# A change to a kernel

A Trainium2 kernel in raw Bass. Each change is traced through the code before it is run; then its result is given, and at the end why.

## The inputs

From the reference program:

~~~python
D_MODEL = 2048
BATCH = 1
SEQ = 256
DEPTH = 2
N_A = DEPTH // 2
N_B = DEPTH - N_A
DA_HEADS = 8
DA_HEAD_DIM = 128
DA_ROT = DA_HEAD_DIM // 4
DA_QKV = 3 * DA_HEADS * 2 * DA_HEAD_DIM
MLA_HEADS = 16
Q_LORA = 384
KV_LORA = 512
QK_NOPE = 128
QK_ROPE = 64
V_DIM = 128
D_FF = 4 * D_MODEL
ROPE_THETA = 500000.0
Q_BLOCK = 128
NORM_EPS = 1e-6
SUBLN_EPS = 1e-5
kernel_name = "yoco_diffattn_mla_hybrid"
_drawn_inputs = setup_inputs
def setup_inputs(seed: int = 0) -> dict:
    key = jax.random.key(seed)
    ks = jax.random.split(key, 24)
    f32 = jnp.float32
    def w(k, shape, fan_in):
        return jax.random.normal(k, shape, f32) * (fan_in ** -0.5)
    def gain(k, shape):
        return 1.0 + 0.02 * jax.random.normal(k, shape, f32)
    return {
        "x": jax.random.normal(ks[0], (BATCH, SEQ, D_MODEL), f32),
        "positions": jnp.broadcast_to(jnp.arange(SEQ, dtype=jnp.int32), (BATCH, SEQ)),
        "a_norm_g": gain(ks[1], (N_A, D_MODEL)),
        "a_w_qkv": w(ks[2], (N_A, D_MODEL, DA_QKV), D_MODEL),
        "a_lambda": 0.1 * jax.random.normal(ks[3], (N_A, 4, DA_HEAD_DIM), f32),
        "a_subln_g": gain(ks[4], (N_A, 2 * DA_HEAD_DIM)),
        "a_w_o": w(ks[5], (N_A, DA_HEADS * 2 * DA_HEAD_DIM, D_MODEL), DA_HEADS * 2 * DA_HEAD_DIM),
        "kv_in_norm_g": gain(ks[6], (D_MODEL,)),
        "w_dkv": w(ks[7], (D_MODEL, KV_LORA + QK_ROPE), D_MODEL),
        "kv_norm_g": gain(ks[8], (KV_LORA,)),
        "w_ukv": w(ks[9], (KV_LORA, MLA_HEADS * (QK_NOPE + V_DIM)), KV_LORA),
        "b_norm_g": gain(ks[10], (N_B, D_MODEL)),
        "b_w_dq": w(ks[11], (N_B, D_MODEL, Q_LORA), D_MODEL),
        "b_q_norm_g": gain(ks[12], (N_B, Q_LORA)),
        "b_w_uq": w(ks[13], (N_B, Q_LORA, MLA_HEADS * (QK_NOPE + QK_ROPE)), Q_LORA),
        "b_w_o": w(ks[14], (N_B, MLA_HEADS * V_DIM, D_MODEL), MLA_HEADS * V_DIM),
        "mlp_norm_g": gain(ks[15], (DEPTH, D_MODEL)),
        "w_up": w(ks[16], (DEPTH, D_MODEL, D_FF), D_MODEL),
        "w_down": w(ks[17], (DEPTH, D_FF, D_MODEL), D_FF),
        "final_norm_g": gain(ks[18], (D_MODEL,)),
    }
def setup_inputs(seed=0):
    import zlib
    import numpy as np
    out = dict(_drawn_inputs(seed))
    spreads = {}
    factors = {'a_subln_g': 4.101,
     'kv_in_norm_g': 8.0,
     'kv_norm_g': 8.0,
     'b_norm_g': 8.0,
     'b_q_norm_g': 8.0,
     'mlp_norm_g': 2.714,
     'final_norm_g': 2.868}
    for name, (base, spread) in spreads.items():
        noise = np.random.default_rng([zlib.crc32(name.encode()), seed]).standard_normal(out[name].shape)
        drawn = base * np.exp(spread * noise) if base else spread * noise
        out[name] = __import__('jax').numpy.asarray(drawn.astype(out[name].dtype))
    for name, factor in factors.items():
        out[name] = (out[name] * factor).astype(out[name].dtype)
    return out
~~~

## The kernel

This version passes the check below. Parts that the changes do not touch are left out, as marked.

~~~python
from contextlib import ExitStack
import concourse.bass as bass
import numpy as np
from concourse import mybir
F32 = mybir.dt.float32
F32R = mybir.dt.float32r
I32 = mybir.dt.int32
ALU = mybir.AluOpType
ACT = mybir.ActivationFunctionType
AX = mybir.AxisListType
P = 128
SEQ, D = 256, 2048
TT = SEQ // P
KC = D // P
NB = 512
DFF = 4 * D
DA_HEADS, DA_DIM, DA_ROT = 8, 128, 32
MLA_HEADS, Q_LORA, KV_LORA, NOPE, ROPE, VDIM = 16, 384, 512, 128, 64, 128
THETA = 500000.0
EPS, SUB_EPS = 1e-6, 1e-5
# ... lines 21 to 25 left out
DA_PAIRS = DA_HEADS // 2
QUARTERS = DFF // D
JB = D // NB
MLA_PAIRS = MLA_HEADS // 2
B_QKV = 0
B_WO = B_QKV + 3 * DA_PAIRS
B_MLP = [B_WO + JB, 0]
# ... lines 33 to 36 left out
B_MLP[1] = B_BWO + JB
B_END = B_MLP[1] + 2 * JB * QUARTERS
U_UP, U_QUARTER = JB, JB + JB // 2
# ... lines 40 to 46 left out
V_INIT, V_WO, V_MLP0, V_BWO, V_MLP1 = 0, 4, 8, 12, 16
# ... lines 48 to 56 left out
def rope_frequencies():
    a = np.float32(THETA) ** (-np.arange(0, DA_ROT, 2, dtype=np.float32) / np.float32(DA_ROT))
    b = np.float32(THETA) ** (-np.arange(0, ROPE, 2, dtype=np.float32) / np.float32(ROPE))
    return np.tile(np.concatenate([a, b]).astype(np.float32)[None], (P, 1))
def trunk(nc, x, positions, a_norm_g, a_w_qkv, a_lambda, a_subln_g, a_w_o, kv_in_norm_g, w_dkv, kv_norm_g,
# ... lines 62 to 70 left out
    out_tok = out[0].rearrange("(t p) n -> p t n", p=P)
    with ExitStack() as ctx:
        def sb(name, shape, dt=F32):
            return ctx.enter_context(nc.sbuf_tensor(name, shape, dt))
        def psum(name, shape):
            return ctx.enter_context(nc.psum_tensor(name, shape, F32))
        def sem(name):
            return ctx.enter_context(nc.semaphore(name))
        xs = sb("xs", [P, TT, D])
        opA = sb("opA", [P, KC, 2, SEQ], F32R)
        opB = sb("opB", [P, KC, 2, SEQ], F32R)
        raw = sb("raw", [P, 4, 4, NB])
        whi = sb("whi", [P, 8, NB], F32R)
        wlo = sb("wlo", [P, 8, NB], F32R)
        stage = sb("stage", [P, TT, NB])
        kv_sb = sb("kv_sb", [P, 2, TT, NB])
# ... lines 87 to 96 left out
        junk = sb("junk", [P, 2, NB])
# ... lines 98 to 104 left out
        cosB, sinB = sb("cosB", [P, TT, ROPE]), sb("sinB", [P, TT, ROPE])
        lam_s = sb("lam_s", [P, 8])
        neg_half = sb("neg_half", [P, 4])
        xss = sb("xss", [P, 5, TT, JB])
# ... lines 109 to 114 stand in the diff
        nmax = sb("nmax", [P, 4, TT])
        bias = sb("bias", [P, 4, TT])
        rowsum = sb("rowsum", [P, 4, TT])
        rinv = sb("rinv", [P, 4, TT])
        rneg = sb("rneg", [P, 4, TT])
        oss = sb("oss", [P, 4])
        oms = sb("oms", [P, 4])
        ors = sb("ors", [P, 4])
# ... lines 123 to 128 stand in the diff
        gain_rows = up_sb[0:G_END, 0, 0, 0:P]
        sq = sq_sb[:].rearrange("p (h f t) -> p h f t", h=2, f=2)
        whi_up = whi[:].rearrange("p (s c) (a n) -> p s (c a) n", s=4, a=2)
        wlo_up = wlo[:].rearrange("p (s c) (a n) -> p s (c a) n", s=4, a=2)
# ... lines 133 to 140 left out
        acc = [psum(f"acc{s}", [P, 2, NB]) for s in range(2)]
        side = [psum(f"side{i}", [P, NB]) for i in range(4)]
        raw_ready = [sem(f"raw_ready{r}") for r in range(4)]
        first_ready = sem("first_ready")
        dq_ready = [sem(f"dq_ready{r}") for r in range(4)]
        x_in = [sem(f"x_in{j}") for j in range(JB)]
        small_in = sem("small_in")
# ... lines 148 to 153 stand in the diff
        gains_ready = sem("gains_ready")
        trig_step = sem("trig_step")
        tables_ready = sem("tables_ready")
        lam_step = sem("lam_step")
        hi_ready = sem("hi_ready")
# ... lines 159 to 170 stand in the diff
        qkT_done = sem("qkT_done")
        qkT_ready = sem("qkT_ready")
        scores_done = sem("scores_done")
        masked = sem("masked")
# ... lines 175 to 199 left out
        latT_done = sem("latT_done")
        latT_hi = sem("latT_hi")
        latT_lo = sem("latT_lo")
# ... lines 203 to 208 stand in the diff
        def _(sp):
            def quad(b, r, src, first=False):
                if not first:
                    sp.wait_ge(lo_ready, 8 * b + 2 * r - 6)
                sp.dma_start(raw[:, r, 0:src.shape[1], 0:src.shape[2]], src).then_inc(raw_ready[r], 16)
# ... lines 214 to 216 left out
            def whole_up(b, w, col):
                for r in range(4):
                    sp.wait_ge(lo_ready, 8 * b + 2 * r - 6)
                    sp.dma_start(raw[:, r].rearrange("p c (a n) -> p (c a) n", a=2),
                                 w[:, 8 * (r % 2):8 * (r % 2) + 8, bass.ds(col + SEQ * (r // 2), SEQ)]).then_inc(raw_ready[r], 16)
            def qkv(p, first):
                if first:
                    sp.dma_start(gain_rows_a, a_norm_g[0].rearrange("(c p) -> c p", p=P)).then_inc(gain_a_in, 16)
                    def small_loads():
                        sp.dma_start(pos_i[:], positions.rearrange("a (t p) -> p (a t)", p=P),
                                      allow_slow_non_contiguous=True).then_inc(small_in, 16)
                        sp.dma_start(invf[:], freqs).then_inc(small_in, 16)
                        sp.dma_start(lam_rows, a_lambda.rearrange("a r n -> (a r n)").partition_broadcast(P).rearrange(
                            "p (r n) -> p r n", r=4)).then_inc(small_in, 16)
                        for row, g in ((G_MLP[0], mlp_norm_g[0]), (G_MLP[1], mlp_norm_g[1]), (G_KVIN, kv_in_norm_g),
                                       (G_B, b_norm_g[0]), (G_KV, kv_norm_g), (G_Q, b_q_norm_g[0]), (G_SUB, a_subln_g[0])):
                            n = g.shape[0] // P
                            sp.dma_start(gain_rows[row - KC:row - KC + n, :], g.rearrange("(c p) -> c p", p=P)).then_inc(gains_in, 16)
                    for j in range(JB):
                        sp.dma_start(xs[:, :, NB * j:NB * j + NB], x_tok[:, :, NB * j:NB * j + NB]).then_inc(x_in[j], 16)
                        if j == JB - 1:
                            small_loads()
                        if j == 0:
                            sp.dma_start(raw[:, 0, 0:2, :], W_QKV[:, 0:2, 0:NB]).then_inc(first_ready, 16)
                            sp.dma_start(raw[:, 0, 2:4, :], W_QKV[:, 2:4, 0:NB]).then_inc(raw_ready[0], 16)
# ... lines 242 to 245 left out
                whole(B_QKV + 3 * p + 1, W_QKV, NB * p + D)
                whole(B_QKV + 3 * p + 2, W_QKV, NB * p + 2 * D)
            qkv(0, True)
            with sp.Fori(1, DA_PAIRS) as p:
                qkv(p, False)
            with sp.Fori(0, JB) as j:
                whole(B_WO + j, W_O, NB * j)
            def mlp(l):
                with sp.Fori(0, QUARTERS) as q:
                    with sp.Fori(0, JB) as j:
                        whole_up(B_MLP[l] + 2 * JB * q + j, W_UP[l], D * q + NB * j)
                    with sp.Fori(0, JB) as j:
                        whole(B_MLP[l] + 2 * JB * q + JB + j, W_DOWN[l], NB * j, row=KC * q)
            mlp(0)
            whole(B_DKV, W_DKV, 0)
            for r in range(4):
                quad(B_RQ, r, W_DKV[:, 4 * r:4 * r + 4, KV_LORA:KV_LORA + ROPE])
                sp.dma_start(raw[:, r, :, ROPE:ROPE + Q_LORA], W_DQ[:, 4 * r:4 * r + 4, :]).then_inc(dq_ready[r], 16)
            with sp.Fori(0, MLA_PAIRS // 2) as g:
                for u in range(2):
                    quad(B_MLA + g, 2 * u, W_UKV[:, :, bass.ds(2 * NB * g + NB * u, NB)])
                    quad(B_MLA + g, 2 * u + 1, W_UQ[:, :, bass.ds(2 * Q_LORA * g + Q_LORA * u, Q_LORA)])
# ... lines 268 to 278 stand in the diff
            nc.gpsimd.memset(ident[:], 0.0).then_inc(const_ready, 1)
            nc.gpsimd.memset(mask[:], 0.0).then_inc(const_ready, 1)
            pool.wait_ge(const_ready, 3)
            nc.gpsimd.affine_select(out=ident[:], in_=ident[:], compare_op=ALU.not_equal, fill=1.0, base=0,
# ... lines 283 to 288 left out
            def stream_scale(t):
                pool.wait_ge(xstat, 2 * t + 2)
                nc.gpsimd.tensor_tensor(rs[:, t, :], xms2[:, t, :], neg_half[:, 0:TT], ALU.pow).then_inc(rs_ready, 1)
            def sub_norm(p):
                pool.wait_ge(oms_ready, p + 1)
                nc.gpsimd.tensor_tensor(ors[:], oms[:], neg_half[:], ALU.pow).then_inc(ors_ready, 1)
            stream_scale(0)
            with pool.Fori(0, DA_PAIRS) as p:
                sub_norm(p)
            stream_scale(2)
# ... lines 299 to 305 stand in the diff
            def wait_bank(s, uses, bank):
                if not (isinstance(uses, int) and uses == 0):
                    pe.wait_ge(drained[s], 2 * uses - 1 + bank)
            def half_tok(b, hf, s, op, n=NB, chunks=2, first=False, last=False, uses=0, urgent=False):
                pe.wait_ge(lo_ready, 8 * b + hf + 1)
                place = 2 * (hf % 4)
                order = [(c, t) for c in range(chunks) for t in range(TT)]
                if urgent and (first or last):
                    order = [(c, t) for t in range(TT) for c in range(chunks)]
                for c, t in order:
                    if first and c == 0:
                        wait_bank(s, uses, t)
                    a_hi, a_lo = (op[c][i][:, P * t:P * t + P] for i in range(2))
                    w_hi, w_lo = whi[:, place + c, 0:n], wlo[:, place + c, 0:n]
                    o = acc[s][:, t, 0:n]
                    mm(o, a_hi, w_hi, start=first and c == 0, stop=False)
                    mm(o, a_hi, w_lo, start=False, stop=False)
                    done = mm(o, a_lo, w_hi, start=False, stop=last and c == chunks - 1)
                    if urgent and last and t == 0 and c == chunks - 1:
                        done.then_inc(bank0_done, 1)
                done.then_inc(pe_halves, 1)
            def chunks_of(buf, c0, n=2):
                return [[buf[:, c0 + c, i, :] for i in range(2)] for c in range(n)]
            def block_tok(b, s, uses, buf, n=NB, ready=None, aside=None, urgent=False):
                for hf in range(8):
                    if ready:
                        ready(hf)
                    half_tok(b, hf, s, chunks_of(buf, 2 * hf), n, first=hf == 0, last=hf == 7, uses=uses,
                             urgent=urgent)
                    if aside and hf in aside:
                        aside[hf]()
            def block_feat(b, uses, ready=None, aside=None):
                for h in range(2):
                    a = acc[1 - h]
                    for g in range(4):
# ... lines 341 to 344 left out
                        for c, f in tiles:
                            if g == 0 and c == 0:
                                wait_bank(1 - h, uses[1 - h], f)
                            mm(a[:, f, :], whi_up[:, g, c, P * f:P * f + P], opA[:, 4 * g + c, :, :],
                               start=g == 0 and c == 0, stop=False, skip_group_check=True)
                        pe.wait_ge(lo_ready, 8 * b + 4 * h + g + 1)
# ... lines 351 to 356 left out
            def transpose_x(v, s=None, uses=None):
                if s is not None:
                    pe.wait_ge(drained[s], 2 * uses)
# ... lines 360 to 409 left out
            def da_values(p, v_drained, banks_read=None):
# ... lines 411 to 413 left out
                for h in range(2):
                    pe.wait_ge(attnT_ready, 2 * p + h + 1)
                    cols = slice(2 * DA_DIM * h, 2 * DA_DIM * (h + 1))
# ... lines 417 to 428 left out
            def opA_ready(first):
                return lambda hf: pe.wait_ge(xT_lo, 4 * (first + hf // 2) + 4)
            def qkv(p, first):
                b = B_QKV + 3 * p
                prev = None if first else p - 1
                if first:
                    block_tok(b, 0, 0, opA, urgent=True, ready=opA_ready(V_INIT), aside={
                        0: lambda: transpose_x_in(1), 1: lambda: transpose_x_in(2), 3: lambda: transpose_x_in(3)})
                else:
                    block_tok(b, 0, 2 * p, opA, urgent=True)
                block_tok(b + 1, 1, p, opA, urgent=True, aside={0: transpose_gains, 5: lambda: transpose_qk(2 * p, 0)} if first else {
# ... lines 440 to 442 left out
                aside = {3: lambda: transpose_qk(2 * p + 1, 2), 5: lambda: da_scores(p, first)}
                if not first:
                    aside[1] = lambda: transpose_o(prev)
                block_tok(b + 2, 0, 2 * p + 1, opA, urgent=True, aside=aside)
# ... lines 447 to 450 left out
            block_tok(B_WO, 1, U_WO[1], opB, ready=lambda hf: pe.wait_ge(opB_lo, 2 * hf + 2), aside={
# ... lines 452 to 454 left out
            def out_proj(b0, uses, v0):
                for j in range(1, JB):
                    s, ps = (j + 1) % 2, j % 2
# ... lines 458 to 463 stand in the diff
                    return [u[s] + U_QUARTER * q + j for s in range(2)]
                def up(q):
                    with pe.Fori(0, JB) as j:
                        block_feat(B_MLP[l] + 2 * JB * q + j, up_uses(q, j))
                def hidden_ready(q):
                    return lambda hf: pe.wait_ge(hid_lo, 2 * JB * (QUARTERS * l + q) + hf + 1)
                for j in range(JB):
                    block_feat(B_MLP[l] + j, up_uses(0, j), ready=None if j else opA_ready(v_in), aside={} if j else {
                        0: lambda: transpose_x(v_in + JB - 1, 0, u[0])})
                with pe.Fori(0, QUARTERS - 1) as q:
                    with pe.Fori(0, JB // 2) as i:
                        for k in range(2):
                            block_tok(B_MLP[l] + 2 * JB * q + JB + 2 * i + k, 1 - k, u[1 - k] + U_QUARTER * q + U_UP + i, opB,
                                      ready=hidden_ready(q))
                    up(q + 1)
# ... lines 479 to 489 stand in the diff
                pe.wait_ge(xT_lo, 4 * (V_MLP0 + JB))
                for k in range(2):
                    for cc in range(2):
# ... lines 493 to 496 left out
            block_tok(B_DKV, 1, U_DKV[1], opA, ready=opA_ready(V_MLP0), aside={
                1: lambda: transpose_x(V_MLP0 + JB - 1, 0, U_DKV[0])})
            block_tok(B_RQ, 0, U_DKV[0], opA, n=ROPE + Q_LORA, aside={2: transpose_ckv})
            def transpose_cq():
                pe.wait_ge(drained[0], 2 * (U_DKV[0] + 1))
                for c in range(3):
                    for t in range(TT):
                        bank, col = (side[3], SEQ * c) if c < 2 else (side[2], SEQ)
                        tr(bank[:, col + P * t:col + P * t + P], kv_sb[:, 1, t, ROPE + P * c:ROPE + P * c + P], ident[:])
# ... lines 506 to 509 left out
            ckvT = chunks_of(opB, 12, 4)
            cqT = chunks_of(opA, 0, 3)
# ... lines 512 to 514 left out
            def half_kv(b, hf, op, first, uses):
                pe.wait_ge(lo_ready, 8 * b + hf + 1)
                place = 2 * (hf % 4)
                for c in range(2):
                    w_hi, w_lo = (w[:, place + c, :].rearrange("p (h a n) -> p h a n", h=2, a=2) for w in (whi, wlo))
                    c_hi, c_lo = op[c]
                    start, end = first and c == 0, not first and c == 1
                    if start:
                        wait_bank(1, uses, 0)
# ... lines 524 to 528 left out
                    if start:
                        wait_bank(1, uses, 1)
                    for t in range(TT):
                        o = acc[1][:, 1, SEQ * t:SEQ * t + SEQ].rearrange("p (h n) -> p h n", h=2)
                        a_hi, a_lo = (v[:, P * t:P * t + P] for v in (c_hi, c_lo))
# ... lines 534 to 609 left out
        def _(act):
            fn = nc.scalar.activation
            def split(b, hf, kind=None):
# ... lines 613 to 622 left out
                if kind in ("dkv", "rq"):
                    for c in range(2):
                        k = 4 * r + c0 + c
                        parts = [(0, NB, G_KVIN)] if kind == "dkv" else [(0, ROPE, G_KVIN), (ROPE, ROPE + Q_LORA, G_B)]
                        for n0, n1, g in parts:
                            done = fn(whi[:, place + c, n0:n1], raw[:, r, c0 + c, n0:n1], ACT.Copy,
                                      scale=gains[:, g + k:g + k + 1])
# ... lines 630 to 641 left out
            def used(b):
                act.wait_ge(pe_halves, 8 * b + 8)
            def x_squares(v, s, uses):
                j = v % JB
                for t in range(TT):
                    act.wait_ge(drained[s], 2 * uses + t - 1)
                    act.wait_ge(xsq, 2 * v + t - 1)
                    fn(junk[:, t, :], xs[:, t, NB * j:NB * j + NB], ACT.Square,
                       accum_out=xss[:, v // JB, t, j:j + 1]).then_inc(xsq, 1)
# ... lines 651 to 659 left out
            def start_tables():
# ... lines 661 to 663 left out
                for tab, k, f0, n, s0, s1 in tables:
                    fn(tab[:, :, 0:n], trig[:, k, :, f0:f0 + n], ACT.Sin, scale=s0)
                    fn(tab[:, :, n:2 * n], trig[:, k, :, f0:f0 + n], ACT.Sin, scale=s1).then_inc(tables_ready, 1)
                act.wait_ge(lam_step, 2)
                fn(lam_s[:, 2:4], lam_s[:, 0:2], ACT.Exp).then_inc(lam_step, 1)
            def start_squares(groups):
                for v in groups:
                    act.wait_ge(x_in[v], 16)
                    for t in range(TT):
                        if v:
                            act.wait_ge(xsq, 2 * v + t - 1)
                        fn(junk[:, t, :], xs[:, t, NB * v:NB * v + NB], ACT.Square,
                           accum_out=xss[:, 0, t, v:v + 1]).then_inc(xsq, 1)
# ... lines 677 to 684 left out
            def drain_scaled(b, s, dst, scale, n=NB):
                act.wait_ge(bank0_done, b + 1)
                for t in range(TT):
                    if t:
                        used(b)
                    fn(dst(t), acc[s][:, t, 0:n], ACT.Copy, scale=scale(t)).then_inc(drained[s], 1)
            def drain_qkv(b, s, dst, i=None):
                act.wait_ge(rs_ready, 1)
                if i is not None and not (isinstance(i, int) and i == 0):
                    act.wait_ge(qkT_done, i)
                drain_scaled(b, s, lambda t: dst[:, t, :], lambda t: rs[:, 0, t:t + 1])
            def copy_qkT(i, dst, b0):
                act.wait_ge(qkT_done, i + 1)
                for k in range(2):
                    fn(dst[:, 2 * k:2 * k + 2, :], side[b0 + k][:].rearrange("p (h t) -> p h t", h=2),
                       ACT.Copy).then_inc(qkT_ready, 1)
# ... lines 701 to 707 left out
            def copy_attnT(heads_before, b0):
                for h in range(2):
                    act.wait_ge(attnT_done, heads_before + h + 1)
                    fn(attnT[:, h, :], side[b0 + h][:, 0:KEYS], ACT.Copy).then_inc(attnT_ready, 1)
            def o_squares(p):
                for h in range(2):
                    act.wait_ge(pv_done, 2 * p + h + 1)
                    for t in range(TT):
                        done = fn(junk[:, h, SEQ * t:SEQ * t + SEQ], side[h][:, SEQ * t:SEQ * t + SEQ], ACT.Square,
                                  accum_out=oss[:, 2 * h + t:2 * h + t + 1])
                done.then_inc(oss_ready, 1)
            def o_scale(p):
                act.wait_ge(ors_ready, p + 1)
                for t in range(TT):
                    done = fn(o_sb[:, 1, t, :], side[1][:, SEQ * t:SEQ * t + SEQ], ACT.Copy,
                              scale=ors[:, 2 + t:3 + t])
                done.then_inc(o_ready[1], 1)
            def o_hi(p):
                for h in range(2):
                    act.wait_ge(oT_done, 2 * p + h + 1)
                    for e in range(2):
                        fn(opB[:, bass.ds(4 * p + 2 * h + e, 1), 0, :], side[h][:, SEQ * e:SEQ * e + SEQ].unsqueeze(1),
                           ACT.Copy, scale=gains[:, G_SUB + e:G_SUB + e + 1]).then_inc(opB_hi, 1)
            def qkv(p, first):
# ... lines 732 to 749 left out
                drain_qkv(b + 2, 0, kv_sb[:, 0])
# ... lines 751 to 760 left out
            def out_proj(b0, uses, v0, gain):
                x_squares(v0, 1, uses[1] + 1)
                for j in range(1, JB):
                    s = (j + 1) % 2
                    body(b0 + j, {4: lambda: x_hi(v0 + j - 1, gain)})
                    x_squares(v0 + j, s, uses[s] + j // 2 + 1)
            out_proj(B_WO, U_WO, V_WO, G_MLP[0])
            def mlp(l, v_in, v_out, nxt, squares_from):
                u = U_MLP[l]
                def cross_terms(b, h):
                    act.wait_ge(pe_halves, 8 * b + 4 * h + 4)
                    fn(up_sb[:, 0], acc[1 - h][:, :, SEQ:2 * SEQ], ACT.Copy).then_inc(cross_done, 1)
                def hid_hi_part(t, j, h):
                    act.wait_ge(sq_done, 2 * t + h + 1)
                    fn(opB[:, bass.ds(4 * j + 2 * h, 2), 0, :], sq[:, h], ACT.Copy).then_inc(hid_hi, 1)
                def up_block(q, j, asides=None):
                    b, t = B_MLP[l] + 2 * JB * q + j, JB * (QUARTERS * l + q) + j
# ... lines 778 to 785 left out
                with act.Fori(0, QUARTERS - 1) as q:
                    with act.Fori(0, JB) as j:
                        body(B_MLP[l] + 2 * JB * q + JB + j)
# ... lines 789 to 791 left out
                for j in range(JB):
                    s = (j + 1) % 2
                    asides = {}
                    if v_out is not None and j:
                        asides[4] = lambda: x_hi(v_out + j - 1, None)
                    if l == 1 and j == JB - 1:
                        for hf in range(3, 8):
# ... lines 799 to 805 stand in the diff
                used(b)
                for t in range(TT):
                    fn(dst[:, t, 0:n], acc[s][:, t, 0:n], ACT.Copy, scale=rs[:, 2, t:t + 1]).then_inc(drained[s], 1)
                for t in range(TT):
# ... lines 810 to 812 left out
                    fn(junk[:, t, 0:n - c0], dst[:, t, c0:n], ACT.Square,
                       accum_out=lss[:, k, t:t + 1]).then_inc(lat_ss, 1)
            def ckv_scaled():
                act.wait_ge(lat_rs, 1)
                for t in range(TT):
                    fn(stage[:, t, :], stage[:, t, :], ACT.Copy, scale=lrs[:, 0, t:t + 1]).then_inc(ckv_ready, 1)
            def latent_hi(buf, c0, n, bank, gain, done_at):
                act.wait_ge(latT_done, done_at)
                for c in range(n):
                    b, col = bank(c)
                    fn(buf[:, c0 + c, 0, :], b[:, col:col + SEQ], ACT.Copy,
                       scale=gains[:, gain + c:gain + c + 1]).then_inc(latT_hi, 1)
            body(B_DKV, {4: lambda: x_hi(V_MLP0 + JB - 1, None)}, kind="dkv", nxt="rq")
            latent(0, B_DKV, 1, stage, KV_LORA, 0)
            body(B_RQ, {3: ckv_scaled, 5: lambda: latent_hi(opB, 12, 4, lambda c: (side[c // 2], SEQ * (c % 2)), G_KV, 2)},
                 kind="rq", nxt="mla")
            latent(1, B_RQ, 0, kv_sb[:, 1], ROPE + Q_LORA, ROPE)
            act.wait_ge(latT_done, 3)
            act.wait_ge(krz_clear, 1)
            for h in range(2):
                half = slice(ROPE * h, ROPE * h + ROPE)
                fn(krz[half, h, :], side[2][half, 0:SEQ], ACT.Copy).then_inc(krT_ready, 1)
            latent_hi(opA, 0, 3, lambda c: (side[3], SEQ * c) if c < 2 else (side[2], SEQ), G_Q, 3)
            def mla_drain_kv(b, hf, par):
                act.wait_ge(pe_halves, 8 * b + hf + 1)
                fn(kT[:, 0:2, :], acc[1][:, 0, :].rearrange("p (h t) -> p h t", h=2), ACT.Copy).then_inc(drained[1], 1)
                fn(kv_sb[:, par, :, 0:2 * VDIM], acc[1][:, 1, :].rearrange("p (t n) -> p t n", t=TT),
                   ACT.Copy).then_inc(drained[1], 1)
            def mla_drain_q(b, hf):
                act.wait_ge(pe_halves, 8 * b + hf + 1)
                for t in range(TT):
                    fn(stage[:, t, 0:Q_LORA], acc[0][:, t, 0:Q_LORA], ACT.Copy,
                       scale=lrs[:, 1, t:t + 1]).then_inc(drained[0], 1)
            def mla_copies(p):
                act.wait_ge(qkT_done, 2 * DA_PAIRS + 2 * p + 1)
                fn(qT[:, 0:2, :], side[0][:].rearrange("p (h t) -> p h t", h=2), ACT.Copy).then_inc(qkT_ready, 1)
                act.wait_ge(qkT_done, 2 * DA_PAIRS + 2 * p + 2)
                fn(qT[:, 2, :], side[2][:, 0:SEQ], ACT.Copy).then_inc(qkT_ready, 1)
            def mla_exps(p):
                exps(4 * DA_PAIRS + 2 * p, (0, 1), (0, 1), MLA_SCALE)
            def mla_hi(p):
                act.wait_ge(pv_done, DA_HEADS + p + 1)
                fn(opB[:, bass.ds(2 * p, 2), 0, :], side[1][:].rearrange("p (h t) -> p h t", h=2),
                   ACT.Copy).then_inc(opB_hi, 1)
# ... lines 857 to 886 left out
                mla_exps(last_pair)
                mla_hi(last_pair - 1)
            body(B_BWO, {3: lambda: mla_copies(last_pair), 5: mla_exps_and_hi, 7: mla_rest})
            out_proj(B_BWO, U_BWO, V_BWO, G_MLP[1])
# ... lines 891 to 901 stand in the diff
            def split(b, hf, kind=None):
                r = hf // 2
                c0, place = 2 * (hf % 2), 2 * (hf % 4)
                dve.wait_ge(hi_ready, 8 * b + hf + 1)
                if kind in ("dkv", "rq"):
                    for c in range(2):
                        k = 4 * r + c0 + c
                        parts = [(0, NB, G_KVIN)] if kind == "dkv" else [(0, ROPE, G_KVIN), (ROPE, ROPE + Q_LORA, G_B)]
                        for n0, n1, g in parts:
                            done = stt(out=wlo[:, place + c, n0:n1], in0=raw[:, r, c0 + c, n0:n1],
                                       scalar=gains[:, g + k:g + k + 1], in1=whi[:, place + c, n0:n1].bitcast(F32),
                                       op0=ALU.mult, op1=ALU.subtract)
                else:
                    n, ch = (Q_LORA, 2 - hf % 2) if kind == "mla" and r % 2 else (NB, 2)
                    done = tt_(wlo[:, place:place + ch, 0:n], raw[:, r, c0:c0 + ch, 0:n],
                               whi[:, place:place + ch, 0:n].bitcast(F32), ALU.subtract)
                done.then_inc(lo_ready, 1)
# ... lines 919 to 926 left out
            def used(b):
                dve.wait_ge(pe_halves, 8 * b + 8)
            def x_lo(v, gain):
                j = v % JB
                for k in range(2):
                    dve.wait_ge(xT_hi, 4 * v + 2 * k + 2)
                    for cc in range(2):
                        c = JB * j + 2 * k + cc
                        src, hi = side[2 * (v % 2) + k][:, SEQ * cc:SEQ * cc + SEQ], opA[:, c, 0, :].bitcast(F32)
                        if gain is None:
                            tt_(opA[:, c, 1, :], src, hi, ALU.subtract).then_inc(xT_lo, 1)
                        else:
                            stt(out=opA[:, c, 1, :], in0=src, scalar=gains[:, gain + c:gain + c + 1], in1=hi,
                                op0=ALU.mult, op1=ALU.subtract).then_inc(xT_lo, 1)
            def stream_stats(t, squared):
                dve.wait_ge(xsq, 2 * JB * (t + 1))
                nc.vector.tensor_reduce(xms[:, t, :], xss[:, t, :, :], AX.X, ALU.add).then_inc(xstat, 1)
                dve.wait_ge(xstat, 2 * t + 1)
                ts_(xms2[:, t, :], xms[:, t, :], 1.0 / D, EPS, ALU.mult, ALU.add).then_inc(xstat, 1)
                if squared:
                    dve.wait_ge(xstat, 2 * t + 2)
                    nc.vector.reciprocal(rs[:, t, :], xms2[:, t, :]).then_inc(rs_ready, 1)
# ... lines 949 to 953 left out
            def angles():
                dve.wait_ge(small_in, 48)
                tt_(lam_rows[:, 0:4:2, :], lam_rows[:, 0:4:2, :], lam_rows[:, 1:4:2, :], ALU.mult).then_inc(lam_step, 1)
                step(nc.vector.tensor_copy(pos_f[:], pos_i[:]))
                dve.wait_ge(lam_step, 1)
                nc.vector.tensor_reduce(lam_s[:, 0:2], lam_rows[:, 0:4:2, :], AX.X, ALU.add).then_inc(lam_step, 1)
# ... lines 960 to 981 left out
            def start_lambda():
                dve.wait_ge(lam_step, 3)
                tt_(lam_s[:, 4:5], lam_s[:, 3:4], lam_s[:, 2:3], ALU.subtract).then_inc(lam_step, 1)
                dve.wait_ge(lam_step, 4)
                ts_(lam_s[:, 5:6], lam_s[:, 4:5], LAM_INIT, None, ALU.subtract).then_inc(lam_step, 1)
# ... lines 987 to 990 left out
            def other_gains():
                dve.wait_ge(gains_t, 2)
                nc.vector.tensor_copy(gains[:, KC:G_SUB], side[3][:, 0:G_SUB - KC]).then_inc(gains_ready, 1)
                ts_(gains[:, G_SUB:G_END], side[3][:, G_SUB - KC:G_END - KC], 1.0 - LAM_INIT, None,
                    ALU.mult).then_inc(gains_ready, 1)
# ... lines 996 to 1000 left out
            def rotate(view, cos, sin, heads, width, i, dest=None):
# ... lines 1002 to 1008 left out
                tt_(a, view, b(cos, 0, width), ALU.mult).then_inc(rope_parts, 1)
                tt_(c[:, :, :, 0:h], view[:, :, :, h:width], b(sin, 0, h), ALU.mult).then_inc(rope_parts, 1)
                tt_(c[:, :, :, h:width], view[:, :, :, 0:h], b(sin, h, width), ALU.mult).then_inc(rope_parts, 1)
                dve.wait_ge(rope_parts, 3 * i + 3)
                if dest is None:
                    tt_(view, a, c, ALU.add).then_inc(roped, 1)
                else:
                    shape = [P, TT, 2, width]
                    tt_(dest.rearrange("p t (h w) -> p t h w", h=2), a.to_broadcast(shape), c.to_broadcast(shape),
                        ALU.add).then_inc(roped, 1)
# ... lines 1019 to 1024 left out
            def softmax_bias(maps_before, m, bank, scale):
                dve.wait_ge(scores_done, maps_before + m + 1)
                tt_(prob[:, m, :], bank[:, 0:KEYS], mask[:], ALU.add).then_inc(masked, 1)
                dve.wait_ge(masked, maps_before + m + 1)
                nc.vector.tensor_reduce(nmax[:, m, 0:1], prob[:, m, 0:P], AX.X, ALU.max)
                nc.vector.tensor_reduce(nmax[:, m, 1:2], prob[:, m, P:KEYS], AX.X, ALU.max).then_inc(maxed, 1)
                dve.wait_ge(maxed, maps_before + m + 1)
                ts_(bias[:, m, :], nmax[:, m, :], -scale, None, ALU.mult).then_inc(bias_ready, 1)
# ... lines 1033 to 1035 left out
            def da_weights(p):
# ... lines 1037 to 1039 left out
                ts_(rneg[:], rinv[:], neg_lam, None, ALU.mult).then_inc(rneg_ready, 1)
                tiles = [(h, t, c0, c1) for h in range(2) for t, (c0, c1) in enumerate(((0, P), (P, KEYS)))]
                for h, t, c0, c1 in tiles:
                    ts_(prob[:, 2 * h, c0:c1], prob[:, 2 * h, c0:c1], rinv[:, 2 * h, t:t + 1], None,
                        ALU.mult).then_inc(half_attn, 1)
                dve.wait_ge(rneg_ready, p + 1)
                for k, (h, t, c0, c1) in enumerate(tiles):
                    dve.wait_ge(half_attn, 4 * p + k + 1)
                    stt(out=attn[:, h, c0:c1], in0=prob[:, 2 * h + 1, c0:c1], scalar=rneg[:, 2 * h + 1, t:t + 1],
                        in1=prob[:, 2 * h, c0:c1], op0=ALU.mult, op1=ALU.add).then_inc(attn_ready, 1)
            def o_means(p):
                dve.wait_ge(oss_ready, p + 1)
                ts_(oms[:], oss[:], 1.0 / (2 * DA_DIM), SUB_EPS, ALU.mult, ALU.add).then_inc(oms_ready, 1)
# ... lines 1053 to 1085 left out
            body(B_WO, {3: lambda: da_weights(last), 6: mean_and_scale, 7: lambda: o_lo(last)})
            def add_product(b, s, uses, cols):
                used(b)
                for t in range(TT):
                    tt_(xs[:, t, cols], acc[s][:, t, :], xs[:, t, cols], ALU.add).then_inc(drained[s], 1)
            def out_proj(b0, uses, v0, gain):
                add_product(b0, 1, uses[1], slice(0, NB))
                for j in range(1, JB):
                    s = (j + 1) % 2
                    body(b0 + j, {4: lambda: x_lo(v0 + j - 1, gain)})
                    add_product(b0 + j, s, uses[s] + j // 2, slice(NB * j, NB * j + NB))
            out_proj(B_WO, U_WO, V_WO, G_MLP[0])
            def mlp(l, v_in, v_out, nxt):
                u = U_MLP[l]
                def square_up(q, j, h):
                    t, s = JB * (QUARTERS * l + q) + j, 1 - h
                    dve.wait_ge(cross_done, 2 * t + h + 1)
                    tt_(up_sb[:, 1], acc[s][:, :, 0:SEQ], up_sb[:, 0], ALU.add).then_inc(drained[s], 2)
                    dve.wait_ge(drained[s], 2 * (u[s] + U_QUARTER * q + j + 1))
                    stt(out=sq[:, h], in0=up_sb[:, 1], scalar=0.0, in1=up_sb[:, 1], op0=ALU.max,
                        op1=ALU.mult).then_inc(sq_done, 1)
                    dve.wait_ge(hid_hi, 2 * t + h + 1)
                    tt_(opB[:, bass.ds(4 * j + 2 * h, 2), 1, :], sq[:, h],
                        opB[:, bass.ds(4 * j + 2 * h, 2), 0, :].bitcast(F32), ALU.subtract).then_inc(hid_lo, 1)
# ... lines 1110 to 1125 stand in the diff
                    up_block(0, j, {} if j else {
                        3: lambda: x_lo(v_in + JB - 1, G_MLP[l]), 5: lambda: stream_stats(2 * l + 1, True)})
                with dve.Fori(0, QUARTERS - 1) as q:
                    with dve.Fori(0, JB // 2) as i:
                        for k in range(2):
                            b, s = B_MLP[l] + 2 * JB * q + JB + 2 * i + k, 1 - k
                            body(b)
                            add_scaled(b, s, 2 * (u[s] + U_QUARTER * q + U_UP + i), bass.ds(NB * (2 * i + k), NB))
# ... lines 1134 to 1136 left out
                for j in range(JB):
                    b, s = B_MLP[l] + 2 * JB * q + JB + j, (j + 1) % 2
                    asides = {}
                    if v_out is not None and j:
                        asides[4] = lambda: x_lo(v_out + j - 1, None)
                    if l == 1 and j == JB - 1:
                        for hf in range(3, 8):
# ... lines 1144 to 1156 stand in the diff
            mlp(0, V_WO, V_MLP0, "dkv")
            def latent_stats(k, width):
                dve.wait_ge(lat_ss, 2 * k + 2)
                ts_(lms[:, k, :], lss[:, k, :], 1.0 / width, EPS, ALU.mult, ALU.add).then_inc(lat_ms, 1)
            def latent_lo(buf, c0, n, bank, before, gain):
                for c in range(n):
                    dve.wait_ge(latT_hi, before + min(n, 2 * (c // 2) + 2))
                    b, col = bank(c)
                    stt(out=buf[:, c0 + c, 1, :], in0=b[:, col:col + SEQ], scalar=gains[:, gain + c:gain + c + 1],
                        in1=buf[:, c0 + c, 0, :].bitcast(F32), op0=ALU.mult, op1=ALU.subtract).then_inc(latT_lo, 1)
            body(B_DKV, {4: lambda: x_lo(V_MLP0 + JB - 1, None), 5: lambda: stream_stats(2, False)}, kind="dkv",
                 nxt="rq")
            latent_stats(0, KV_LORA)
            body(B_RQ, {5: lambda: latent_lo(opB, 12, 4, lambda c: (side[c // 2], SEQ * (c % 2)), 0, G_KV)},
# ... lines 1171 to 1173 left out
            rotate(kv_sb[:, 1, :, 0:ROPE].unsqueeze(2), cosB, sinB, 1, ROPE, 2 * DA_PAIRS, stage[:, :, 0:2 * ROPE])
# ... lines 1175 to 1184 left out
            def mla_weights(p):
# ... lines 1186 to 1188 left out
                for h in range(2):
                    for t, (c0, c1) in enumerate(((0, P), (P, KEYS))):
                        ts_(attn[:, h, c0:c1], prob[:, h, c0:c1], rinv[:, h, t:t + 1], None,
                            ALU.mult).then_inc(attn_ready, 1)
            def mla_lo(p):
                dve.wait_ge(opB_hi, 4 * DA_PAIRS + p + 1)
                tt_(opB[:, bass.ds(2 * p, 2), 1, :], side[1][:].rearrange("p (h t) -> p h t", h=2),
                    opB[:, bass.ds(2 * p, 2), 0, :].bitcast(F32), ALU.subtract).then_inc(opB_lo, 1)
# ... lines 1197 to 1213 left out
                mla_pair(g, 1, 2 * g + 1)
            mla_pair(MLA_PAIRS // 2 - 1, 0, MLA_PAIRS - 2)
            mla_pair(MLA_PAIRS // 2 - 1, 1, MLA_PAIRS - 1, nxt=None)
            last_pair = MLA_PAIRS - 1
# ... lines 1218 to 1228 stand in the diff
def kernel(**inputs):
    import concourse.bacc as _bacc
    from concourse.bass_utils import run_bass_kernel_spmd as _run
    nc = _bacc.Bacc("TRN2", target_bir_lowering=False, num_devices=1)
    arrays, args = {}, []
    for name in _INS:
        a = np.ascontiguousarray(inputs[name])
# ... lines 1236 to 1239 left out
    args.append(nc.dram_tensor("out_0", (1, SEQ, D), F32, kind="ExternalOutput").ap())
# ... lines 1241 to 1243 left out
~~~

## The check

Each version is built for the chip and then run in the instruction-level simulator with its race detector on. The run must end, and the outputs must be finite and agree with the reference within bounds. A version can fail by a data race, a semaphore race, a deadlock, NaN or inf, wrong values, a read of memory that it has not written, or a refusal by the build. The simulator fills memory that was never written with NaN and refuses most reads of bytes that still belong to an earlier tile.

## Change 1, to the kernel above

~~~diff
--- before.py
+++ after.py
@@ -109,6 +109,7 @@
         xms = sb("xms", [P, 5, TT])
         xms2 = sb("xms2", [P, 5, TT])
         rs = sb("rs", [P, 5, TT])
+        xss_most = sb("xss_most", [P, TT])
         lss = sb("lss", [P, 2, TT])
         lms = sb("lms", [P, 2, TT])
         lrs = sb("lrs", [P, 2, TT])
@@ -123,6 +124,7 @@
         qT = qkT[:, 0, :].rearrange("p (h t) -> p h t", h=4)
         kT = qkT[:, 1, :].rearrange("p (h t) -> p h t", h=4)
         g_out = qkT[:].rearrange("p a n -> p (a n)")
+        y_first = kv_sb[:]
         y_sb = [kv_sb[:, 0], kv_sb[:, 1], stage[:], o_sb[:].rearrange("p h t (a n) -> p (h t a) n", a=1).rearrange(
             "p (t k) n -> p t (k n)", t=TT)]
         gain_rows_a = up_sb[0:KC, 0, 0, P:2 * P]
@@ -148,6 +150,7 @@
         gain_a_in = sem("gain_a_in")
         gains_in = sem("gains_in")
         g_out_in = sem("g_out_in")
+        g_out_ready = sem("g_out_ready")
         out_done = sem("out_done")
         const_ready = sem("const_ready")
         gains_t = sem("gains_t")
@@ -159,12 +162,14 @@
         lo_ready = sem("lo_ready")
         pe_halves = sem("pe_halves")
         bank0_done = sem("bank0_done")
+        last_tile = sem("last_tile")
         drained = [sem(f"drained{s}") for s in range(2)]
         xT_done = sem("xT_done")
         xT_hi = sem("xT_hi")
         xT_lo = sem("xT_lo")
         xsq = sem("xsq")
         xstat = sem("xstat")
+        x_last = sem("x_last")
         rs_ready = sem("rs_ready")
         rope_parts = sem("rope_parts")
         roped = sem("roped")
@@ -203,6 +208,7 @@
         krT_ready = sem("krT_ready")
         krz_clear = sem("krz_clear")
         xg_ready = sem("xg_ready")
+        y2_ready = sem("y2_ready")
         out_ready = [sem("out_ready0"), sem("out_ready1")]
         block = ctx.enter_context(nc.Block())
         @block.sync
@@ -268,11 +274,12 @@
             with sp.Fori(0, JB) as j:
                 whole(B_BWO + j, W_BO, NB * j)
             mlp(1)
-            for j in range(JB):
-                for t in range(TT):
-                    sp.wait_ge(out_ready[t], j + 1)
-                sp.dma_start(out_tok[:, :, NB * j:NB * j + NB], y_sb[j]).then_inc(out_done, 16)
-            sp.wait_ge(out_done, 16 * JB)
+            for t in range(TT):
+                sp.wait_ge(out_ready[t], 2)
+                sp.dma_start(out_tok[:, t, 0:2 * NB].rearrange("p (j n) -> p j n", j=2), y_first[:, :, t, :]).then_inc(out_done, 16)
+                sp.wait_ge(out_ready[t], 3)
+                sp.dma_start(out_tok[:, t, 3 * NB:4 * NB], y_sb[3][:, t, :]).then_inc(out_done, 16)
+            sp.wait_ge(out_done, 16 * 3 * TT)
         @block.gpsimd
         def _(pool):
             nc.gpsimd.memset(neg_half[:], -0.5).then_inc(const_ready, 1)
@@ -299,7 +306,9 @@
             for k in range(2):
                 pool.wait_ge(lat_ms, k + 1)
                 nc.gpsimd.tensor_tensor(lrs[:, k, :], lms[:, k, :], neg_half[:, 0:TT], ALU.pow).then_inc(lat_rs, 1)
-            stream_scale(4)
+            for t in range(TT):
+                pool.wait_ge(xstat, 11 + t)
+                nc.gpsimd.tensor_tensor(rs[:, 4, t:t + 1], xms2[:, 4, t:t + 1], neg_half[:, 0:1], ALU.pow).then_inc(rs_ready, 1)
         @block.tensor
         def _(pe):
             mm, tr = nc.tensor.matmul, nc.tensor.transpose
@@ -458,6 +467,20 @@
                     block_tok(b0 + j, s, uses[s] + j // 2, opB, aside={
                         1: lambda: transpose_x(v0 + j - 1, ps, uses[ps] + (j - 1) // 2 + 1)})
             out_proj(B_WO, U_WO, V_WO)
+            def last_block(b, s, uses):
+                for hf in range(4):
+                    half_tok(b, hf, s, chunks_of(opB, 2 * hf), first=hf == 0, uses=uses, urgent=True)
+                for t in range(TT):
+                    for hf in range(4, 8):
+                        pe.wait_ge(lo_ready, 8 * b + hf + 1)
+                        for c in range(2):
+                            a_hi, a_lo = (opB[:, 2 * hf + c, i, P * t:P * t + P] for i in range(2))
+                            w_hi, w_lo = whi[:, 2 * (hf % 4) + c, :], wlo[:, 2 * (hf % 4) + c, :]
+                            o = acc[s][:, t, :]
+                            mm(o, a_hi, w_hi, start=False, stop=False)
+                            mm(o, a_hi, w_lo, start=False, stop=False)
+                            done = mm(o, a_lo, w_hi, start=False, stop=hf == 7 and c == 1)
+                    done.then_inc(last_tile, 1)
             def mlp(l, v_in, v_out):
                 u = U_MLP[l]
                 def up_uses(q, j):
@@ -479,11 +502,14 @@
                 q = QUARTERS - 1
                 for j in range(JB):
                     s, ps = (j + 1) % 2, j % 2
+                    if l == 1 and j == JB - 1:
+                        last_block(B_MLP[l] + 2 * JB * q + JB + j, s, u[s] + U_QUARTER * q + U_UP + j // 2)
+                        continue
                     aside = {}
                     if v_out is not None and j:
                         aside[1] = lambda: transpose_x(v_out + j - 1, ps, u[ps] + U_QUARTER * q + U_UP + (j - 1) // 2 + 1)
                     block_tok(B_MLP[l] + 2 * JB * q + JB + j, s, u[s] + U_QUARTER * q + U_UP + j // 2, opB,
-                              ready=hidden_ready(q), aside=aside, urgent=l == 1 and j == JB - 1)
+                              ready=hidden_ready(q), aside=aside)
             mlp(0, V_WO, V_MLP0)
             def transpose_ckv():
                 pe.wait_ge(ckv_ready, TT)
@@ -799,7 +825,12 @@
                             split(B_MLP[l] + 2 * JB * q + JB + j, hf)
                     else:
                         body(B_MLP[l] + 2 * JB * q + JB + j, asides, nxt=nxt if j == JB - 1 else None)
-                    x_squares(squares_from + j, s, u[s] + U_QUARTER * q + U_UP + j // 2 + 1)
+                    if l == 0 or j < JB - 1:
+                        x_squares(squares_from + j, s, u[s] + U_QUARTER * q + U_UP + j // 2 + 1)
+            def last_squares(t):
+                act.wait_ge(x_last, t + 1)
+                act.wait_ge(xsq, 2 * (V_MLP1 + JB - 1) + t - 1)
+                fn(junk[:, t, :], xs[:, t, D - NB:D], ACT.Square, accum_out=xss[:, 4, t, JB - 1:JB]).then_inc(xsq, 1)
             mlp(0, V_WO, V_MLP0, "dkv", V_MLP0)
             def latent(k, b, s, dst, n, c0):
                 act.wait_ge(rs_ready, 3)
@@ -891,11 +922,15 @@
             act.wait_ge(opB_lo, 4 * DA_PAIRS + MLA_PAIRS)
             act.dma_start(g_out, final_norm_g.partition_broadcast(P)).then_inc(g_out_in, 16)
             mlp(1, V_BWO, None, None, V_MLP1)
-            act.wait_ge(rs_ready, 5)
-            for j in range(JB):
-                act.wait_ge(xg_ready, 2 * j + 1)
-                fn(y_sb[j][:, 0, :], y_sb[j][:, 0, :], ACT.Copy,
-                   scale=rs[:, 4, 0:1]).then_inc(out_ready[0], 1)
+            last_squares(0)
+            for t in range(TT):
+                act.wait_ge(rs_ready, 5 + t)
+                act.wait_ge(xg_ready, 5 + t)
+                fn(y_sb[2][:, t, :], y_sb[2][:, t, :], ACT.Copy, scale=rs[:, 4, t:t + 1]).then_inc(y2_ready, 1)
+                act.wait_ge(y2_ready, t + 1)
+                act.dma_start(out_tok[:, t, 2 * NB:3 * NB], y_sb[2][:, t, :]).then_inc(out_done, 16)
+                if t == 0:
+                    last_squares(1)
         @block.vector
         def _(dve):
             tt_, ts_, stt = nc.vector.tensor_tensor, nc.vector.tensor_scalar, nc.vector.scalar_tensor_tensor
@@ -1110,16 +1145,11 @@
                 def up_block(q, j, asides=None):
                     body(B_MLP[l] + 2 * JB * q + j, {**(asides or {}), 7: lambda: square_up(q, j, 0)})
                     square_up(q, j, 1)
-                def add_scaled(b, s, prior, cols, urgent=False):
-                    if urgent:
-                        dve.wait_ge(bank0_done, B_WO + 1)
-                    else:
-                        used(b)
+                def add_scaled(b, s, prior, cols):
+                    used(b)
                     dve.wait_ge(drained[s], prior)
                     dve.wait_ge(rs_ready, 2 * l + 2)
                     for t in range(TT):
-                        if urgent and t:
-                            used(b)
                         stt(out=xs[:, t, cols], in0=acc[s][:, t, :], scalar=rs[:, 2 * l + 1, t:t + 1],
                             in1=xs[:, t, cols], op0=ALU.mult, op1=ALU.add).then_inc(drained[s], 1)
                 for j in range(JB):
@@ -1144,13 +1174,12 @@
                             split(b, hf)
                     else:
                         body(b, asides, nxt=nxt if j == JB - 1 else None)
-                    end = l == 1 and j == JB - 1
-                    add_scaled(b, s, 2 * (u[s] + U_QUARTER * q + U_UP + j // 2), slice(NB * j, NB * j + NB), urgent=end)
+                    if l == 1 and j == JB - 1:
+                        continue
+                    add_scaled(b, s, 2 * (u[s] + U_QUARTER * q + U_UP + j // 2), slice(NB * j, NB * j + NB))
                     if l == 1:
-                        dve.wait_ge(g_out_in, 16)
+                        dve.wait_ge(g_out_ready, 1)
                         for t in range(TT):
-                            if t and end:
-                                stream_stats(4, False)
                             dve.wait_ge(drained[s], 2 * (u[s] + U_QUARTER * q + U_UP + j // 2) + t + 1)
                             tt_(y_sb[j][:, t, :], xs[:, t, NB * j:NB * j + NB],
                                 g_out[:, NB * j:NB * j + NB], ALU.mult).then_inc(xg_ready, 1)
@@ -1218,11 +1247,27 @@
             body(B_BWO, {4: lambda: mla_softmax(last_pair), 5: lambda: mla_weights(last_pair),
                          6: lambda: mla_lo(last_pair - 1), 7: lambda: mla_lo(last_pair)})
             out_proj(B_BWO, U_BWO, V_BWO, G_MLP[1])
+            dve.wait_ge(g_out_in, 16)
+            ts_(g_out, g_out, float(np.sqrt(D)), None, ALU.mult).then_inc(g_out_ready, 1)
             mlp(1, V_BWO, None, None)
-            dve.wait_ge(rs_ready, 5)
-            for j in range(JB):
-                dve.wait_ge(xg_ready, 2 * j + 2)
-                ts_(y_sb[j][:, 1, :], y_sb[j][:, 1, :], rs[:, 4, 1:2], None, ALU.mult).then_inc(out_ready[1], 1)
+            cols = slice(D - NB, D)
+            dve.wait_ge(xsq, 2 * (V_MLP1 + JB - 1))
+            nc.vector.tensor_reduce(xms[:, 4, :], xss[:, 4, :, 0:JB - 1], AX.X, ALU.add).then_inc(xstat, 1)
+            dve.wait_ge(xstat, 9)
+            ts_(xss_most[:], xms[:, 4, :], D * EPS, None, ALU.add).then_inc(xstat, 1)
+            for t in range(TT):
+                dve.wait_ge(last_tile, t + 1)
+                stt(out=xs[:, t, cols], in0=acc[0][:, t, :], scalar=rs[:, 3, t:t + 1], in1=xs[:, t, cols], op0=ALU.mult,
+                    op1=ALU.add).then_inc(x_last, 1)
+                dve.wait_ge(x_last, t + 1)
+                tt_(y_sb[3][:, t, :], xs[:, t, cols], g_out[:, cols], ALU.mult).then_inc(xg_ready, 1)
+                dve.wait_ge(xsq, 2 * (V_MLP1 + JB - 1) + t + 1)
+                dve.wait_ge(xstat, 10)
+                ts_(xms2[:, 4, t:t + 1], xss[:, 4, t, JB - 1:JB], xss_most[:, t:t + 1], None, ALU.add).then_inc(xstat, 1)
+                dve.wait_ge(rs_ready, 5 + t)
+                dve.wait_ge(xg_ready, 2 * (JB - 1) + t + 1)
+                for j in (0, 1, 3):
+                    ts_(y_sb[j][:, t, :], y_sb[j][:, t, :], rs[:, 4, t:t + 1], None, ALU.mult).then_inc(out_ready[t], 1)
 _INS = ["x", "positions", "a_norm_g", "a_w_qkv", "a_lambda", "a_subln_g", "a_w_o", "kv_in_norm_g", "w_dkv",
         "kv_norm_g", "w_ukv", "b_norm_g", "b_w_dq", "b_q_norm_g", "b_w_uq", "b_w_o", "mlp_norm_g", "w_up", "w_down",
         "final_norm_g"]
~~~

### Trace

1. Hunks in order.
 - SBUF: adds `xss_most` [P,2]. Adds view `y_first = kv_sb[:]`.
 - Semaphores: adds `g_out_ready`, `last_tile`, `x_last`, `y2_ready`.
 - SP tail: per-t stores of y 0/1 and y 3; final wait `16 * 3 * TT`.
 - Pool: `stream_scale(4)` becomes two [P,1] pows waiting on `xstat` 11 and 12.
 - PE: `last_block` replaces `block_tok` for layer 1, j=3, in `acc[0]`; it increments `pe_halves` four times, then `last_tile` twice.
 - ACT: skips `x_squares` for j=3, adds `last_squares(t)`, and its tail scales and stores `y_sb[2]`.
 - DVE: `add_scaled` loses `urgent`; j=3 leaves by `continue`; `g_out` is scaled by sqrt(D) in place; a new tail follows.

2. PE start of the last block. j=3 gives s=(3+1)%2=0, and DVE's tail reads `acc[0]`, so they match. `U_QUARTER` = 4+2 = 6, so uses = u[0]+18+4+1 = u[0]+23. In `half_tok` at hf=0, `wait_bank(s, uses, t)` waits for `drained[0]` >= 2·uses-1+t. The j=1 `add_scaled` (use u[0]+22) brings the count to 2·uses. Both banks are therefore free before their `start` matmul. With `last=False` nothing increments `bank0_done`, and the only wait that counted that extra one, `B_WO + 1`, is removed.

3. Was the lost `ready=hidden_ready(q)` needed? Its thresholds do not depend on j, and j=0..2 already waited on PE for `hid_lo` up to hf=7 of the same quarter. Those waits precede `last_block` in the stream, so the opB reads stay ordered.

4. Weights of hf 4..7. They occupy places 0..7 in full, and both t passes read them. Each pass waits on `lo_ready` 8b+hf+1. The splits of hf 4..7 reuse the places of hf 0..3, and `half_tok` still gives `pe_halves` up to 8b+4. Nothing printed waits for 8b+5..8b+8 now: DVE's `used(b)` for this block is gone. The split's own reuse wait is on a left-out line; reuse needs only the first four counts. No block comes later to overwrite the places.

5. Bank conflict? `done.then_inc(last_tile, 1)` for t=0 sits on the last matmul into `acc[0][:, 0]`; matmuls complete in program order according to the Trainium skill's TensorE page. PE then writes `acc[0][:, 1]`. Each is 512 fp32 = 2 KiB, its own bank, so DVE reading bank t=0 does not meet the PE writes. The t=1 read waits for `last_tile` 2. Accumulation starts once per bank, at hf=0, c=0, and stops at hf=7, c=1.

6. Lost `drained[s], prior` wait before the stt on `xs[:, t, cols]`. The earlier writer is DVE's q=2, j=3 `add_scaled`, which ends `drained[0]` at 2(u+18). `square_up` at q=3, j=0, h=1 waited for `drained[0]` >= 2(u+19), and the j=1 product loop waited for still more. DVE has observed that write finished. `rs[:, 3]` is covered by the `rs_ready` 4 wait in j=0..2. Old ACT reads of xs were covered when `stream_stats(3)` waited for `xsq` 32. Closed.

7. `xstat`. Four `stream_stats` calls (0,1,2,3) give 8. The tail reduce gives 9, `xss_most` 10, `xms2` column 0 gives 11 and column 1 gives 12. Pool's 11+t matches. DVE waits 9 before reading `xms`, and 10 before taking `xss_most[:, t:t+1]` as scalar. A wait or an explicit drain is necessary there, and a wait is present.

8. `xsq`. v=0..18 give 38; the reduce over `xss[:, 4, :, 0:JB - 1]` waits for 2·19 = 38, so exactly three written columns are read. `last_squares(0)` waits 37, which frees `junk[:, 0]` (written at count 37), then makes 39. `last_squares(1)` waits 38 and makes 40. DVE waits 39+t before reading `xss[:, 4, t, 3]`. ACT reads xs after `x_last` t+1, so the stt has landed. Only ACT increments here.

9. `rs_ready`. Pool 1, DVE 2, Pool 3, DVE 4, then Pool 5 and 6. ACT and DVE wait 5+t. Pool's operands are [P,1] in SBUF, with no PSUM. `xss_most` and `rs` columns are legal [P,1] fp32 scalars, and each ts_ has one tensor input.

10. `xg_ready`. j=0..2 give 6; the tail gives 7 and 8. ACT's `y_sb[2][:, t]` is increment 5+t, which it waits for. DVE waits 7+t, so y 0, 1 and 3 of row t are complete before in-place scaling. `tt_` into `y_sb[3]` follows DVE's own `x_last` wait. `g_out` columns are ready because j=0 waited for `g_out_ready`.

11. `g_out`. DVE waits `g_out_in` 16 after its `out_proj`; ACT issues that load after its own `out_proj` and after `opB_lo`. ACT's `out_proj` needs DVE's `add_product` only up to j=3, which precedes DVE's wait. No cycle arises. The scaling ends with `g_out_ready`; j=0..2 wait on it, so no unscaled gain is read.

12. Deadlock in the tail at t=0: PE gives `last_tile` 1, DVE `x_last` 1, ACT `xsq` 39, DVE `xstat` 11, Pool `rs_ready` 5, then DVE and ACT continue. ACT's `last_squares(1)` follows its t=0 store and needs `x_last` 2, which DVE issues after its own t=0 scaling, independent of that store. t=1 then runs the same chain. PE has issued both passes on its own. No engine waits backwards.

13. Values. xms2 = sum of squares + D·EPS; rs is its -0.5 power; the gain carries sqrt(D). The product is x·g/sqrt(mean+EPS), with EPS scaled correctly.

14. Stores. `out_ready[t]` counts j=0,1,3 on DVE only; SP waits 2, then 3. `y_first[:, :, t, :]` is [P,2,512], equal to the rearranged destination. y 3 goes to columns 1536:2048; ACT's y 2 goes to 1024:1536 after `y2_ready` t+1. Could two queues on `out_done` confuse a wait? There are 4 SP and 2 ACT stores, 6·16 = 96, and the only wait is 16·3·2 = 96, so it needs every increment; the partial-count hazard in the Trainium skill's DMA page does not apply.

15. Weighing: the riskiest new access is DVE's read of `acc[0][:, 0, :]` while PE fills the neighbouring bank, closed by `done.then_inc(last_tile, 1)` and `dve.wait_ge(last_tile, t + 1)`. The removed `prior` wait is closed by `square_up`. All counts agree, and space grows by a few bytes. The forecast is a pass.

Verdict before the run: it passes the check (chance of passing: 90 in 100).

### Result

The version passed the check.

## Why change 1 passed

A near version deadlocked:

~~~text
DeadlockException: Deadlock detected!
simulate(): machine quiescent with 5 timeline(s) still parked — deadlock:
  The program has branches, so an instruction said to be still to come may never run.
  Core 0: ACT is stuck at I-8517 (EventSemaphore, just before kernel.py:926): rs_ready (Sem138) is 4 and must be >= 5. Everything found on this core that adds to it has run; DVE I-10137 (Reciprocal, kernel.py:980) is the last in program order.
  Core 0: DVE is stuck at I-10613 (EventSemaphore, just before kernel.py:1267): rs_ready (Sem138) is 4 and must be >= 5. Everything found on this core that adds to it has run; DVE I-10137 (Reciprocal, kernel.py:980) is the last in program order.
[cut]
~~~

From that version to this one:

~~~diff
--- before.py
+++ after.py
@@ -307,4 +307,7 @@
                 pool.wait_ge(lat_ms, k + 1)
                 nc.gpsimd.tensor_tensor(lrs[:, k, :], lms[:, k, :], neg_half[:, 0:TT], ALU.pow).then_inc(lat_rs, 1)
+            for t in range(TT):
+                pool.wait_ge(xstat, 11 + t)
+                nc.gpsimd.tensor_tensor(rs[:, 4, t:t + 1], xms2[:, 4, t:t + 1], neg_half[:, 0:1], ALU.pow).then_inc(rs_ready, 1)
         @block.tensor
         def _(pe):
~~~

The place most easily broken is the join of three engines at the end. ACT waits `act.wait_ge(rs_ready, 5 + t)` and DVE waits `dve.wait_ge(rs_ready, 5 + t)`. Before the tail, `rs_ready` gets only four increments: Pool's `stream_scale(0)`, DVE's reciprocal for stream 1, `stream_scale(2)`, and DVE's reciprocal for stream 3. Counts 5 and 6 must come from the new Pool loop. It waits for `xstat` 11 and 12, which DVE's two `ts_(xms2[:, 4, t:t + 1], ...)` supply after 8 + 1 + 1.

The near version differs only by lacking that loop. Its message reads `rs_ready (Sem138) is 4 and must be >= 5` for both ACT and DVE, and names the `Reciprocal` as the last increment. The other three of the five parked timelines are cut; SP, waiting on `out_ready[0]`, is likely one.

With the loop there is no backward wait. DVE issues `xms2` column t before its own wait. ACT runs `last_squares(0)` before its first, and `last_squares(1)` needs only `x_last` 2, which DVE reaches after scaling row 0.

The deciding rule comes from the code: a threshold can be met only if that many increments exist and none sits behind the wait. The message confirms it. A run on a chip: not run.

The trace in hindsight. The forecast was right. Step 9 decided it: "Pool 1, DVE 2, Pool 3, DVE 4, then Pool 5 and 6", with step 12 showing the chain runs without a cycle. The near run's value 4 confirms the first four counts. Recounted: `xstat` 8 to 12, `xsq` 38 to 40, `xg_ready` 6 to 8, `out_done` 6·16 = 96. Step 4 says openly that the split's reuse wait is on a left-out line; the pass settles that doubt for the simulator. Step 15 named another access as the riskiest, while the near version broke at the count of step 9.

To carry over. When a helper call that fed a semaphore is replaced by a per-tile loop and the waits move to per-tile thresholds, count every increment of that semaphore across all engines and check that the last threshold is reached by increments that no waiter for that threshold stands in front of.
